# A change to a kernel

A Trainium2 kernel in raw Bass. Each change is traced through the code before it is run; then its result is given, and at the end why.

## The inputs

From the reference program:

~~~python
D_MODEL = 1024
BATCH = 1
SEQ = 128
DEPTH = 1
DEC_BATCH = 1
DEC_SEQ = 512
PAST_LEN = 128
GRID_W = 64
CHUNK = GRID_W
N_HEADS = 4
HEAD_DIM = 256
D_MLSTM = N_HEADS * HEAD_DIM
N_FGROUPS = 4
FGROUP_DIM = 128
D_FOURIER = N_FGROUPS * FGROUP_DIM
N_EXPERTS = 16
N_EGROUPS = 4
EXPERTS_PER_GROUP = N_EXPERTS // N_EGROUPS
TOP_K = 2
D_EXPERT = 512
ALPHA = (2 * DEPTH) ** 0.25
BETA = (8 * DEPTH) ** -0.25
LN_EPS = 1e-6
SPLIT_POINTS = (D_MLSTM, 2 * D_MLSTM, 3 * D_MLSTM, 4 * D_MLSTM, 4 * D_MLSTM + D_FOURIER,
                4 * D_MLSTM + D_FOURIER + D_MODEL, 4 * D_MLSTM + D_FOURIER + 2 * D_MODEL)
GATE_OFFSET = 4 * D_MLSTM + D_FOURIER + 2 * D_MODEL
N_IN = GATE_OFFSET + 4 * N_HEADS
kernel_name = "mlstm_fnet_gated_moe_diffusion_step"
_drawn_inputs = setup_inputs
def setup_inputs(seed: int = 0) -> dict:
    key = jax.random.key(seed)
    ks = jax.random.split(key, 26)
    nrm = lambda k, shape, s: jax.random.normal(k, shape, jnp.float32) * s
    b_in = nrm(ks[8], (DEPTH, N_IN), 0.02)
    f_bias = jax.random.uniform(ks[9], (DEPTH, 2 * N_HEADS), jnp.float32, 3.0, 6.0)
    b_in = b_in.at[:, GATE_OFFSET + 2 * N_HEADS:].add(f_bias)
    return {
        "x_prompt": nrm(ks[0], (BATCH, SEQ, D_MODEL), 1.0),
        "x_sample": nrm(ks[1], (DEC_BATCH, DEC_SEQ, D_MODEL), 1.0),
        "state_C": nrm(ks[2], (DEC_BATCH, DEPTH, 2, N_HEADS, HEAD_DIM, HEAD_DIM), 0.1),
        "state_n": nrm(ks[3], (DEC_BATCH, DEPTH, 2, N_HEADS, HEAD_DIM), 0.1),
        "state_m": nrm(ks[4], (DEC_BATCH, DEPTH, 2, N_HEADS), 1.0),
        "c": nrm(ks[5], (DEC_BATCH, D_MODEL), 1.0),
        "c_ctx": nrm(ks[6], (D_MODEL,), 1.0),
        "w_in": nrm(ks[7], (DEPTH, D_MODEL, N_IN), D_MODEL ** -0.5),
        "b_in": b_in,
        "w_a": nrm(ks[10], (DEPTH, D_MLSTM, D_MODEL), D_MLSTM ** -0.5),
        "w_b": nrm(ks[11], (DEPTH, D_FOURIER, D_MODEL), D_FOURIER ** -0.5),
        "w_out": nrm(ks[12], (DEPTH, D_MODEL, D_MODEL), BETA * D_MODEL ** -0.5),
        "g_head": 1.0 + nrm(ks[13], (DEPTH, D_MLSTM), 0.02),
        "ln1_g": 1.0 + nrm(ks[14], (DEPTH, D_MODEL), 0.02),
        "ln1_b": nrm(ks[15], (DEPTH, D_MODEL), 0.02),
        "ln2_g": 1.0 + nrm(ks[16], (DEPTH, D_MODEL), 0.02),
        "ln2_b": nrm(ks[17], (DEPTH, D_MODEL), 0.02),
        "w_ada": nrm(ks[18], (DEPTH, D_MODEL, 6 * D_MODEL), 0.5 * D_MODEL ** -0.5),
        "b_ada": nrm(ks[19], (DEPTH, 6 * D_MODEL), 0.02),
        "w_router": nrm(ks[20], (D_MODEL, N_EXPERTS), D_MODEL ** -0.5),
        "b_router": nrm(ks[21], (N_EXPERTS,), 0.01),
        "w_gate": nrm(ks[22], (DEPTH, N_EXPERTS, D_MODEL, D_EXPERT), D_MODEL ** -0.5),
        "w_up": nrm(ks[23], (DEPTH, N_EXPERTS, D_MODEL, D_EXPERT), D_MODEL ** -0.5),
        "w_down": nrm(ks[24], (DEPTH, N_EXPERTS, D_EXPERT, D_MODEL), BETA * D_EXPERT ** -0.5),
    }
def setup_inputs(seed=0):
    import zlib
    import numpy as np
    out = dict(_drawn_inputs(seed))
    spreads = {}
    factors = {'state_C': 8.0,
     'state_n': 8.0,
     'state_m': 8.0,
     'g_head': 46.721,
     'ln2_g': 23.254,
     'ln2_b': 23.386,
     'b_router': 19.143}
    for name, (base, spread) in spreads.items():
        noise = np.random.default_rng([zlib.crc32(name.encode()), seed]).standard_normal(out[name].shape)
        drawn = base * np.exp(spread * noise) if base else spread * noise
        out[name] = __import__('jax').numpy.asarray(drawn.astype(out[name].dtype))
    for name, factor in factors.items():
        out[name] = (out[name] * factor).astype(out[name].dtype)
    return out
~~~

## The kernel

This version passes the check below. Parts that the changes do not touch are left out, as marked.

~~~python
from contextlib import ExitStack
import numpy as np
import concourse.bass as bass
from concourse import mybir
F32 = mybir.dt.float32
F32R = mybir.dt.float32r
I32 = mybir.dt.int32
ALU = mybir.AluOpType
ACT = mybir.ActivationFunctionType
AX = mybir.AxisListType.X
P = 128
D = 1024
KT = D // P
TL, TC = 512, 128
T = TL + TC
NT = T // P
NL = TL // P
# ... lines 18 to 44 left out
def build(nc, a):
    ctx = ExitStack()
    with ctx:
# ... lines 48 to 53 left out
        mod_d = nc.dram_tensor("mod_d", (2, 6 * D), F32, kind="Internal").ap()
        h2_d = nc.dram_tensor("h2_d", (P + T, D), F32, kind="Internal").ap()
        y_acc = nc.dram_tensor("y_acc", (P + T, D), F32, kind="Internal").ap()
# ... lines 57 to 65 left out
        r1 = sb("r1", [P, 5184])
        r2 = sb("r2", [P, 8192])
        r3 = sb("r3", [P, 5120])
        zf = z[:, :, :].rearrange("p f t -> p (f t)")
# ... lines 70 to 73 left out
        stack = zf[0:92, 0:P]
        wgate_raw = zf[:, 128:256].rearrange("p (k n) -> p k n", k=KT)
        wgate = zf[:, 256:1280].rearrange("p (k n) -> p k n", k=KT)
        xT = zf[:, 2048:7168].rearrange("p (k t) -> p k t", k=KT)
        h_tmp = [zf[:, 7168 + s * T:7168 + (s + 1) * T] for s in range(2)]
        wgate_hl = at("wgate_hl", [P, 2, KT, P], Z_AT + 4 * 8448)
        ada_first = [w.rearrange("p (k n) -> p k n", k=KT) for w in (r1[:, 0:4096], r3[:, 0:4096])]
        ada_end = [w.rearrange("p (k n) -> p k n", k=KT) for w in (r2[:, 0:2048], r2[:, 2048:4096], zf[:, 15872:17920], zf[:, 17920:19968])]
        ada_ring = [zf[:, 11776 + s * 4096:15872 + s * 4096].rearrange("p (k n) -> p k n", k=KT) for s in range(2)]
        ada_acc = [[zf[:, 19968 + (2 * s + c) * 512:19968 + (2 * s + c + 1) * 512] for c in range(2)] for s in range(2)]
        mod = zf[0:2, 22016:28160]
        ln1_two = [zf[0:2, 19456 + n * D:19456 + (n + 1) * D] for n in range(2)]
        mod_ends = [mod[:, 0:2 * D].rearrange("c (g n) -> c g n", g=2)[:, :, 512 + 256 * n:768 + 256 * n] for n in range(2)]
        gate_i, gate_f, log_f, tmp_g, b_row, m_row, zero_row, bm_row = (zf[0:GR, 28160 + n * T:28160 + (n + 1) * T] for n in range(8))
        w_hl2 = at("w_hl2", [P, 2, 2, KT, P], Z_AT + 4 * 15360)
        vaug = zf[:, ZV * T:ZV * T + NL * H * 257].rearrange("p (t h v) -> p t h v", t=NL, h=H)
        v_ctx = zf[:, ZV * T + NL * H * 257:ZV * T + 5120]
        vaug_ctx = r1[:, 4112:4112 + H * 257].rearrange("p (h v) -> p h v", h=H)
        c0T = r1[:, 0:8 * 2 * 257].rearrange("p (j b v) -> p j b v", j=8, b=2)
# ... lines 93 to 101 left out
        four_a = zf[:, 0:NT * NG * P].rearrange("p (t c g f) -> p t c g f", t=NT, g=NG, c=2)
        four_l = zf[:, ZK * T:ZK * T + 2 * NL * HALF].rearrange("p (c s t) -> p c s t", c=2, s=NL)
        t128_sb = zf[:, ZK * T + 2 * NL * HALF:ZK * T + 2 * NL * HALF + 3 * P]
        U_AT = ZU * T
        four_p = zf[:, U_AT:U_AT + 2 * HALF].rearrange("p (n t) -> p n t", n=2)
        four_q = zf[:, U_AT + 2 * HALF:U_AT + 2 * (HALF + ODD)].rearrange("p (n t) -> p n t", n=2)
        four_pc = zf[:, U_AT + 1024:U_AT + 1280].rearrange("p (n t) -> p n t", n=2)
        four_qc = zf[:, U_AT + 1280:U_AT + 1536].rearrange("p (n t) -> p n t", n=2)
        wb_mid = zf[0:NG, U_AT + 1536:U_AT + 2560]
        wa_sb = r2[:, :].rearrange("p (k n) -> p k n", k=KT)
        K2_AT = ZK * T + 2 * NL * HALF + 3 * P
        wb_near = [zf[:, K2_AT:K2_AT + 1024], zf[:, 4 * T:4 * T + 1024]]
        wb_far = [[zf[:, K2_AT + 1024 + b * 512:K2_AT + 1536 + b * 512] for b in range(2)],
                  [zf[:, K2_AT + 2048:K2_AT + 2560], zf[:, ZV * T + 4112:ZV * T + 4624]]]
        wb_even = r1[:, 0:2048].rearrange("p (n d) -> p n d", n=2)
        wb_odd = r1[:, 2048:4096].rearrange("p (n d) -> p n d", n=2)
        yb_mix = [r3[:, 4096 + s * 512:4608 + s * 512] for s in range(2)]
        wa_lo = at("wa_lo", [P, KT, D], R2_AT)
# ... lines 120 to 122 left out
        wo_raw = [zf[:, n * 8192:n * 8192 + 4096].rearrange("p (k n) -> p k n", k=KT) for n in range(2)]
# ... lines 124 to 127 left out
        xr = r3[:, :].rearrange("p (t d) -> p t d", t=NT)
        rows1 = r2[:, :].rearrange("p (r d) -> p r d", r=8)
        LN_SEEN, FIN_SEEN = 2, 2 + NT
        G1L, G1C, S2L, S2C, H2L, H2C, LN1G, LN1B = range(8)
        h2 = r1[:, 0:5120].rearrange("p (t d) -> p t d", t=NT)
        h2T = [zf[:, 16384 + s * 1024:16384 + (s + 1) * 1024].rearrange("p (k t) -> p k t", k=KT) for s in range(2)]
# ... lines 134 to 148 left out
        const_i = zf[:, 22528:22528 + NC].bitcast(I32)
        const_f = zf[:, 22784:22784 + NC]
# ... lines 151 to 154 left out
        d_hl = at("d_hl", [P, 2, 4, D], R2_AT)
        g_raw, u_raw, d_raw = zf[:, 18432:22528], zf[:, 8192:12288], zf[:, 12288:16384]
        hg = zf[:, 22528:23552]
        hgT_hl = at("hgT_hl", [P, 2, D], R1_AT)
        aT_hl = at("aT_hl", [P, 2, DE], R1_AT + 4 * 2048)
        y_sb = r1[:, 3072:4096]
        act_a = r1[:, 4096:4608]
# ... lines 162 to 168 stand in the diff
        out = [zf[:, (2 * t + 1) * 1024:(2 * t + 2) * 1024] for t in range(NT)]
        fin_junk = zf[:, 10240:11264]
        ident = sb("ident", [P, P])
        mask_neg = sb("mask_neg", [P, 2, P])
        before = sb("before", [P, P])
        pick = sb("pick", [P, 4])
        ones = sb("ones", [P, P])
        zeros = sb("zeros", [P, P])
        row_keep = sb("row_keep", [P, 1])
        neg_keep = sb("neg_keep", [P, 1])
        cols = sb("cols", [P, 92])
# ... lines 180 to 187 left out
        bias_v = dc[:, :, :].rearrange("p j t -> p (j t)")
        v_rest = sb("v_rest", [P, 16])
        ctx_inv = sb("ctx_inv", [P, 16])
        a_col = sb("a_col", [P, NT, GR])
        late = a_col[:, :, :].rearrange("p t g -> p (t g)")
        slot_f, wtok = (late[:, 10 * n:10 * n + 10].rearrange("p (k t) -> p k t", k=2) for n in range(2))
        fin_mean, fin_sq, alpha_rstd = (late[:, 30 + NT * n:30 + NT * n + NT] for n in range(3))
# ... lines 195 to 200 stand in the diff
        bn = sb("bn", [P, 20, 6])
        mv = sb("mv", [P, 20, 2])
        rstd = sb("rstd", [P, 20])
        mv4 = mv[:, :, :].rearrange("p (t h) c -> p t h c", h=H)
        rstd4 = rstd[:, :].rearrange("p (t h) -> p t h", h=H)
        eps_col = sb("eps_col", [P, 1])
        wr_sb = sb("wr_sb", [P, KT, E])
# ... lines 208 to 210 left out
        last_tile = sb("last_tile", [1, E], I32)
        two_banks = [pb(f"bank{n}") for n in range(4)]
        bank = [two_banks[n // 2][:, n % 2 * 512:n % 2 * 512 + 512] for n in range(8)]
# ... lines 214 to 222 left out
        ada_end_full = [sem(f"ada_end_full{s}") for s in range(4)]
# ... lines 224 to 249 left out
        pool_chain = sem("pool_chain")
# ... lines 251 to 304 left out
        x1_ready = sem("x1_ready")
# ... lines 306 to 316 left out
        const_ready = sem("const_ready")
# ... lines 318 to 329 left out
        silu_ready = sem("silu_ready")
        a_ready = sem("a_ready")
        a_turned = sem("a_turned")
        aT_ready = sem("aT_ready")
        down_mm = sem("down_mm")
        y_out = sem("y_out")
        y_stored = sem("y_stored")
# ... lines 337 to 342 stand in the diff
        fin_mm = sem("fin_mm")
        fin_scaled = sem("fin_scaled")
        fin_read = sem("fin_read")
        out_ready = sem("out_ready")
        out_stored = sem("out_stored")
        def tiles_of(eng, e):
            return (eng.value_load(last_tile[0:1, bass.ds(e - 1, 1)], min_val=0, max_val=SLOT_TILES - 1) + 1,
                    eng.value_load(last_tile[0:1, bass.ds(e, 1)], min_val=1, max_val=SLOT_TILES - 1))
# ... lines 351 to 358 left out
        def _(sp):
# ... lines 360 to 364 left out
            def load_raw(src, blk, s):
                sp.dma_start(raw[s].rearrange("p k n -> p (k n)"), src[bass.ds(blk, 1)].rearrange("b p n -> (b p) n")).then_inc(raw_full[s], 16)
            def load_late(m, s):
                sp.dma_start(ada_ring[s].rearrange("p k n -> p (k n)"), a["w_ada_blocks"][bass.ds(m + 4, 1)].rearrange("b p n -> (b p) n")).then_inc(ada_full[s], 16)
            for s, n in enumerate(FIRST_ADA):
                for half in range(2):
                    cols = slice(half * 2048, half * 2048 + 2048)
                    sp.dma_start(ada_first[s].rearrange("p k n -> p (k n)")[:, cols], a["w_ada_blocks"][n][:, cols]).then_inc(ada_first_full[2 * s + half], 16)
            def load_x(n):
                sp.dma_start(xT[:, 4 * n:4 * n + 4, :].rearrange("p k t -> p (k t)"), a["x_cols"][:, n * 4 * T:(n + 1) * 4 * T]).then_inc(xT_loaded[n], 16)
            for s in range(4):
                sp.dma_start(ada_end[s].rearrange("p k n -> p (k n)"), a["w_ada_ends"][s]).then_inc(ada_end_full[s], 16)
# ... lines 377 to 383 left out
            def load_raws(i, late):
                for s in range(2):
                    sp.wait_ge(w_lo, 4 * i + 2 * s - 2)
                    load_raw(a["w_in_blocks"], 2 * i + s, s)
                    if late:
# ... lines 389 to 393 left out
            sp.dma_start(bias_v, a["b_in"][0, ZV * P:ZV * P + D].partition_broadcast(P)).then_inc(ln1_loaded, 16)
            sp.wait_ge(ada_dve, 32 + 16 * LATE_ADA)
            sp.wait_ge(late_mm, LATE_ADA)
            for n, src in enumerate((a["ln1_g"], a["ln1_b"])):
                sp.dma_start(ln1_two[n], src[0, :].partition_broadcast(2)).then_inc(ln1_loaded, 16)
# ... lines 399 to 401 left out
            sp.dma_start(y_acc[P:P + T, :].rearrange("(p r) (c n) -> p (r c) n", p=P, n=P),
                         zeros[:, :].unsqueeze(1).to_broadcast([P, NT * KT, P])).then_inc(h2_stored, 16)
            sp.dma_start(h2_d[0:P, :].rearrange("p (c n) -> p c n", n=P), zeros[:, :].unsqueeze(1).to_broadcast([P, KT, P])).then_inc(h2_stored, 16)
# ... lines 405 to 432 left out
            sp.dma_start(xr[:, 0:NL, :].rearrange("p t d -> p (t d)"), a["x_rows"][:, 0:NL * D]).then_inc(x_loaded, 16)
# ... lines 434 to 436 left out
            for r, src in ((G1L, mod_d[0, 2 * D:3 * D]), (G1C, mod_d[1, 2 * D:3 * D])):
                sp.dma_start(rows1[:, r, :], src.partition_broadcast(P)).then_inc(x_loaded, 16)
            sp.wait_ge(y_gated, KT)
            sp.dma_start(xr[:, NL, :], a["x_rows"][:, NL * D:NT * D]).then_inc(x_loaded, 16)
            for s, rows in enumerate((((S2L, mod_d[0, 4 * D:5 * D]), (H2L, mod_d[0, 3 * D:4 * D]), (LN1G, a["ln1_g"][0, :]), (LN1B, a["ln1_b"][0, :])),
                                      ((S2C, mod_d[1, 4 * D:5 * D]), (H2C, mod_d[1, 3 * D:4 * D])))):
                for r, src in rows:
                    sp.dma_start(rows1[:, r, :], src.partition_broadcast(P)).then_inc(rows1_loaded[s], 16)
            def load_gate_up(e, which=(0, 1)):
                for w, name, full, lo in [((g_raw, "w_gate_rows", wg_full, g_lo), (u_raw, "w_up_rows", wu_full, u_lo))[n] for n in which]:
                    if not (isinstance(e, int) and e == 0):
                        sp.wait_ge(lo, 2 * e)
                    sp.dma_start(w, a[name][bass.ds(e, 1)].rearrange("e p n -> (e p) n")).then_inc(full, 16)
            def load_down(e):
                if not (isinstance(e, int) and e == 0):
                    sp.wait_ge(d_lo, 2 * e)
                sp.dma_start(d_raw, a["w_down_rows"][bass.ds(e, 1)].rearrange("e p n -> (e p) n")).then_inc(wd_full, 16)
# ... lines 454 to 469 left out
            for tt in range(NT):
                sp.dma_start(yt[tt], y_acc[P + tt * P:P + (tt + 1) * P, :]).then_inc(yt_loaded[tt], 16)
# ... lines 472 to 474 left out
            for n in range(2):
                half = slice(n * 512, (n + 1) * 512)
                sp.wait_ge(out_ready, NL + n + 1)
                sp.dma_start(a["y_prompt"][0, :, half], out[NL][:, half]).then_inc(out_stored, 16)
# ... lines 479 to 483 left out
        def _(pool):
            chain = [0]
            def then(ins):
                chain[0] += 1
                ins.then_inc(pool_chain, 1)
                pool.wait_ge(pool_chain, chain[0])
            nc.gpsimd.dma_start(wgate_raw[:, :, :], a["w_in_gates"].rearrange("p (k n) -> p k n", k=KT)).then_inc(misc_loaded, 16)
            then(nc.gpsimd.memset(gbias[:, :], 0.0))
            with nc.allow_non_contiguous_dma(reason="a few words"):
                for kind in range(2):
                    for d in range(2):
                        c = GATE_OFF + 8 * kind + 4 * d
                        nc.gpsimd.dma_start(gbias[32 * d:32 * d + 4, kind:kind + 1], a["b_in"][0, c:c + 4].rearrange("(h o) -> h o", o=1)).then_inc(misc_loaded, 16)
# ... lines 497 to 499 left out
            nc.gpsimd.affine_select(out=ident[:, :], in_=ident[:, :], compare_op=ALU.not_equal, fill=1.0, base=0,
                                    pattern=[[-1, P]], channel_multiplier=1).then_inc(pool_setup, 1)
# ... lines 502 to 504 left out
            for d in range(2):
                m = mask_neg[:, d, :]
                sign = 1 if d == 0 else -1
                nc.gpsimd.affine_select(out=m, in_=m, compare_op=ALU.is_ge, fill=NEG, base=0,
                                        pattern=[[sign, P]], channel_multiplier=-sign).then_inc(pool_setup, 1)
            then(nc.gpsimd.memset(before[:, :], 1.0))
            nc.gpsimd.affine_select(out=before[:, :], in_=before[:, :], compare_op=ALU.is_gt, fill=0.0, base=0,
                                    pattern=[[1, P]], channel_multiplier=-1).then_inc(pool_setup, 1)
            for i in range(4):
                then(nc.gpsimd.memset(pick[:, i:i + 1], 1.0 if i in (0, 3) else 0.0))
            for i in range(EPG):
                then(nc.gpsimd.memset(rev4[:, i:i + 1], float(EPG - i)))
            for i in range(NT):
                then(nc.gpsimd.memset(thresh[:, i:i + 1], float(P * i) if i else -1.0))
            nc.gpsimd.memset(wgate[:, :, :], 0.0).then_inc(pool_setup, 1)
            then(nc.gpsimd.memset(eps_col[:, :], EPS))
            nc.gpsimd.memset(row_keep[:, :], 1.0).then_inc(pool_chain, 1)
            nc.gpsimd.memset(neg_keep[:, :], -1.0).then_inc(pool_chain, 1)
            chain[0] += 2
            pool.wait_ge(pool_chain, chain[0])
# ... lines 525 to 528 left out
            nc.gpsimd.dma_start(y_acc[0:P, :].rearrange("p (c n) -> p c n", n=P), zeros[:, :].unsqueeze(1).to_broadcast([P, KT, P])).then_inc(y_stored, 16)
            pool.wait_ge(hT_ready, KT)
            nc.gpsimd.dma_start(m0_bc[:, :], a["state_m"].rearrange("a b d h -> (a b d h)").partition_broadcast(P)).then_inc(misc_loaded, 16)
            nc.gpsimd.dma_start(wr_sb[:, :, :], a["w_router"].rearrange("(k p) n -> p k n", p=P)).then_inc(misc_loaded, 16)
            nc.gpsimd.dma_start(br_bc[:, :], a["b_router"].partition_broadcast(P)).then_inc(misc_loaded, 16)
            pool.wait_ge(mod_ready, N_ADA + 1)
            nc.gpsimd.dma_start(mod_d, mod).then_inc(mod_stored, 16)
# ... lines 536 to 543 left out
            nc.gpsimd.iota(const_i[:, 0:P], pattern=[[1, P]], base=-P, channel_multiplier=0).then_inc(pool_chain, 1)
            nc.gpsimd.iota(const_i[:, P:P + ROW_TILES], pattern=[[P, ROW_TILES]], base=0, channel_multiplier=0).then_inc(pool_chain, 1)
            nc.gpsimd.iota(const_i[:, P + ROW_TILES:P + 2 * ROW_TILES], pattern=[[1, ROW_TILES]], base=1, channel_multiplier=0).then_inc(pool_chain, 1)
            nc.gpsimd.iota(const_i[:, P + 2 * ROW_TILES:NC - 1], pattern=[[0, 2], [P, NT]], base=P, channel_multiplier=1).then_inc(pool_chain, 1)
            nc.gpsimd.iota(const_i[:, NC - 1:NC], pattern=[[0, 1]], base=0, channel_multiplier=1).then_inc(pool_chain, 1)
            chain[0] += 5
            pool.wait_ge(pool_chain, chain[0])
            nc.gpsimd.tensor_copy(const_f, const_i).then_inc(const_ready, 1)
            pool.wait_ge(table_ready, 1)
            pool.wait_ge(h2_stored, 16 * (NT + 2))
            pool.wait_ge(o_mm, 2 * NT)
            def gather(j):
                nc.gpsimd.tensor_copy(tok_cell[:, :], slot_tok[:, bass.ds(j, 1)]).then_inc(cell_ready, 1)
                pool.wait_ge(cell_ready, j)
                pool.sem_inc(waited, 1)
                nc.gpsimd.indirect_dma_start(hg, None, h2_d, bass.IndirectOffsetOnAxis(ap=tok_cell[:, :], axis=0)).then_inc(hg_full, 16)
            def next_rows(j):
# ... lines 561 to 578 stand in the diff
            with pool.Fori(0, SLOT_TILES - 1) as m:
                with pool.If(m < last_one):
# ... lines 581 to 588 stand in the diff
            A = nc.scalar.activation
            chain = [0]
            def then(ins):
                chain[0] += 1
                ins.then_inc(act_chain, 1)
                act.wait_ge(act_chain, chain[0])
            act.dma_start(mod, a["b_ada"][0, :].partition_broadcast(2)).then_inc(stack_loaded, 16)
            act.wait_ge(cols_ready, 1)
            A(cond[:, :], cols[:, 0:16], ACT.Silu).then_inc(cond_ready, 1)
            def high(full, f, first=False, u=None, w=w_hl):
                if f % 2 == 0:
                    act.wait_ge(raw_full[f // 2], 16 * full)
                if not first:
                    act.wait_ge(w_used, u - 1)
                A(w[:, f % 2, 0], raw[f // 2][:, :, (f % 2) * P:(f % 2 + 1) * P], ACT.Copy).then_inc(w_hi, 1)
            for k in range(KT):
# ... lines 605 to 620 left out
                if k == 5:
                    act.wait_ge(ada_mm, 3)
                    for f in range(2):
                        high(1, f, first=True)
# ... lines 625 to 631 left out
            def z_block(b, last=False, fifth=False, gate=False):
                for f in range(4):
                    act.wait_ge(z_mm, 4 * b + f + 1)
                    first_half = A(z[:, bass.ds(4 * b + f, 1), 0:TH].rearrange("p a t -> p (a t)"), bank[2 * (f % 2)][:, 0:TH], ACT.Sigmoid if gate else ACT.Identity,
                                   bias=cols[:, bass.ds(16 + 4 * b + f, 1)])
                    if not gate:
                        first_half.then_inc(z_out, 1)
                    else:
                        act.wait_ge(w_used, 4 * b + f + 1)
                        A(z[:, bass.ds(4 * b + f, 1), TH:T].rearrange("p a t -> p (a t)"), bank[2 * (f % 2) + 1][:, 0:TH], ACT.Sigmoid,
                          bias=cols[:, bass.ds(16 + 4 * b + f, 1)]).then_inc(z_out, 1)
# ... lines 643 to 765 left out
            for tt in range(NT + 2):
# ... lines 767 to 775 left out
                if tt == 0:
                    act.wait_ge(rows1_loaded[0], 16 * 4)
                    A(rows1[:, LN1B, :], rows1[:, LN1B, :], ACT.Copy, scale=ALPHA).then_inc(ln1b_scaled, 1)
# ... lines 779 to 794 left out
            def store_y(n):
                act.wait_ge(down_mm, n)
                act.wait_ge(y_stored, 16 * n)
                weight = slot_w[:, bass.ds(n - 1, 1)]
                A(y_sb[:, 0:512], bank[5][:, :], ACT.Copy, scale=weight).then_inc(y_out, 1)
                A(y_sb[:, 512:D], bank[6][:, :], ACT.Copy, scale=weight).then_inc(y_out, 1)
            def step(j, e, first=False, last_of_expert=False, last_of_all=False, split=False):
                act.wait_ge(gate_mm, j + 1)
                if not first:
                    act.wait_ge(a_ready, j)
                A(silu_g, bank[0][:, :], ACT.Silu).then_inc(silu_ready, 1)
                if not first:
                    aT_high(j)
                if last_of_expert:
                    split_high(g_hl, g_raw, wg_full, g_hi, e + 1)
                if split:
# ... lines 811 to 819 stand in the diff
                    act.wait_ge(up_mm, j + 1)
                    split_high(u_hl, u_raw, wu_full, u_hi, e + 1)
                if not first:
                    store_y(j)
            def split_down(e):
                if isinstance(e, int) and e == E - 1:
                    act.wait_ge(u_lo, 2 * E)
# ... lines 827 to 829 left out
            def expert(e, lo, last, first=False):
                ahead = not (isinstance(e, int) and e == E - 1)
                only = last
                with act.If(lo < last):
                    step(lo, e, first=first)
# ... lines 835 to 838 left out
                    if first:
                        last = first_last(act, least=1)
                    step(last, e, last_of_expert=ahead, last_of_all=not ahead)
                with act.If(only < lo + 1):
                    step(lo, e, first=first, last_of_expert=ahead, last_of_all=not ahead, split=not ahead)
# ... lines 844 to 849 left out
            then(A(slot_w[:, 0:ROW_TILES], bank[6][:, 0:ROW_TILES], ACT.Copy))
            expert(0, 0, last, first=True)
# ... lines 852 to 858 left out
            for tt in range(NT):
                y = two_banks[(tt + 1) % 4][:, :]
                act.wait_ge(fin_mm, tt + 1)
                then(A(fin_junk, y, ACT.Identity, scale=-1.0 / D, accum_out=fin_mean[:, tt:tt + 1]))
                then(A(fin_junk, y, ACT.Square, bias=fin_mean[:, tt:tt + 1], accum_out=fin_sq[:, tt:tt + 1]))
                A(rstd[:, tt:tt + 1], fin_sq[:, tt:tt + 1], ACT.Sqrt, scale=1.0 / D, bias=eps_col[:, 0:1]).then_inc(std_ready, 1)
        @block.tensor
        def _(pe):
            MM = nc.tensor.matmul
# ... lines 868 to 873 left out
            def three(dst, sta, mov, start, stop):
                MM(dst, sta(0), mov(0), start=start, stop=False)
                MM(dst, sta(0), mov(1), start=False, stop=False)
                return MM(dst, sta(1), mov(0), start=False, stop=stop)
            def turn_mod(ks):
                for k in ks:
                    for kind in range(2):
                        n = 8 * kind + k
# ... lines 882 to 884 left out
            for s in range(2):
                pe.wait_ge(ada_first_full[2 * s], 16)
                for k in range(4):
                    MM(bank[s][0:2, :], cond_k[:, k, :], ada_first[s][:, k, :], start=(k == 0), stop=False)
            pe.wait_ge(pool_setup, 7)
            for s in range(2):
                pe.wait_ge(ada_dve, 8 * s + 8)
                for c in range(2):
                    last = MM(bank[s][0:2, :], pick[:, 2 * c:2 * c + 2], ada_acc[s][c], start=False, stop=(c == 1))
# ... lines 894 to 896 left out
            def end_ada(s, b, half):
                pe.wait_ge(ada_end_full[s], 16)
                for k in range(KT):
                    last = MM(bank[b][0:2, half * 256:half * 256 + 256], cond_k[:, k, :], ada_end[s][:, k, :], start=(k == 0), stop=(k == KT - 1))
# ... lines 901 to 904 left out
            for c in range(2):
                last = MM(bank[0][0:2, 0:256], pick[:, 2 * c:2 * c + 2], ada_acc[0][c][:, 0:256], start=(c == 0), stop=(c == 1))
# ... lines 907 to 962 left out
            for n in range(2 * NT):
                src = (gate_i, bm_row)[n // NT]
# ... lines 965 to 983 left out
            def ctx_nums(d):
                for h in range(H):
                    MM(bank[4 + h][:, 0:257], dc[:, 4 * d + h, :], vaug_ctx[:, h, :], start=True, stop=True).then_inc(ctx_num_mm, 1)
# ... lines 987 to 1145 left out
            def router(tt):
# ... lines 1147 to 1153 left out
                for k in range(KT):
                    pe.wait_ge(h2T_ready, 2 * tt + k // 4 + 1)
                    last = MM(bank[4][:, tt * E:(tt + 1) * E], h2T[tt % 2][:, k, :], wr_sb[:, k, :], start=(k == 0), stop=(k == KT - 1))
# ... lines 1157 to 1183 left out
            def spin(count, b):
                for _ in range(count):
                    MM(bank[b][:, 0:P], before[:, :], ones[:, :], start=True, stop=True)
            spin(20, 6)
            pe.wait_ge(routing_in, 1)
            for t in range(1, NT + 1):
                MM(bank[5][:, t * E:(NT + 1) * E], ones_r[:, :], chosen_r[:, 0:(NT + 1 - t) * E], start=(t == 1), stop=False)
            MM(bank[5][:, E:NT * E], before_r[:, :], chosen_r[:, E:NT * E], start=False, stop=False)
            last = MM(bank[5][:, 0:E], before_r[:, :], chosen_r[:, 0:E], start=False, stop=True)
            last.then_inc(routing_mm, 1)
            spin(24, 6)
            pe.wait_ge(routing_in, 2)
            for n in range(2 * NT):
                last = MM(bank[7][:, 0:ROW_TILES], in_row_r[:, n, :], in_tile_r[:, n, :], start=(n == 0), stop=(n == 2 * NT - 1))
# ... lines 1198 to 1216 left out
            def down(n, e, end=False):
                aT = aT_end if end else aT_hl
                hl = d_end if isinstance(e, int) and e == E - 1 else d_hl
                pe.wait_ge(aT_ready, n)
                for b in range(2):
                    for f in range(4):
                        if b == 0 and f % 2 == 0:
                            pe.wait_ge(d_lo, 2 * e + f // 2 + 1)
                        last = three(bank[(0 if end else 5) + b][:, :], lambda n: aT[:, n, f * P:(f + 1) * P], lambda n: hl[:, n, f, b * 512:(b + 1) * 512], f == 0, f == 3)
                    if end or b == 1:
# ... lines 1227 to 1238 left out
                    turn_rows(j + 1)
                pe.wait_ge(silu_ready, j + 1)
                down(j, e_before)
            pe.wait_ge(table_ready, 1)
            pe.wait_ge(slots_ready, 1)
            last = first_last(pe)
            pe.wait_ge(routing_in, 3)
# ... lines 1246 to 1252 stand in the diff
            turn_rows(1)
            with pe.Fori(1, MAX_TILES) as t:
                with pe.If(t < last + 1):
                    step(t, 0, 0)
            with pe.Fori(1, E - 1) as e:
                lo, last = tiles_of(pe, e)
                step(lo, e, e - 1)
# ... lines 1260 to 1264 left out
            with pe.If(last < lo + 1):
                step(lo, E - 1, E - 2, last_of_all=True)
                down(last + 1, E - 1, end=True)
            with pe.If(lo < last):
                step(lo, E - 1, E - 2)
                with pe.Fori(1, MAX_TILES - 1) as t:
                    with pe.If(lo + t < last):
# ... lines 1272 to 1291 stand in the diff
                last.then_inc(fin_mm, 1)
        @block.vector
        def _(dve):
            V = nc.vector
            chain = [0]
            def then(ins):
                chain[0] += 1
                ins.then_inc(dve_chain, 1)
                dve.wait_ge(dve_chain, chain[0])
            dve.wait_ge(cols_turned, 1)
            V.tensor_copy(cols[:, :], bank[7][:, 0:92]).then_inc(cols_ready, 1)
            def low(u, f, w=w_hl):
                dve.wait_ge(w_hi, u + 1)
                V.tensor_tensor(w[:, f % 2, 1], raw[f // 2][:, :, (f % 2) * P:(f % 2 + 1) * P], w[:, f % 2, 0].bitcast(F32), ALU.subtract).then_inc(w_lo, 1)
            def h_low(k):
                dve.wait_ge(h_hi, k + 1)
                V.tensor_tensor(hT_lo[:, k, :], h_tmp[k % 2], hT_hi[:, k, :].bitcast(F32), ALU.subtract).then_inc(hT_ready, 1)
            made = [0]
            def partial(accs, w, ks, first):
                for k in ks:
                    for c in range(2):
                        col = cond[:, 8 * c + k:8 * c + k + 1]
                        if k == first:
# ... lines 1315 to 1319 left out
            def mod_cols(lo, hi, n):
# ... lines 1321 to 1323 left out
                chain[0] += 1
                V.tensor_scalar_add(mcols[:, 8 + lo:8 + hi, :], turned[:, 8 + lo:8 + hi, :], 1.0).then_inc(mcols_ready, 1)
                dve.wait_ge(dve_chain, chain[0])
# ... lines 1327 to 1348 left out
            dve.wait_ge(ada_end_full[0], 16)
# ... lines 1350 to 1358 left out
            V.tensor_tensor(wgate_hl[:, 1], wgate, wgate_hl[:, 0].bitcast(F32), ALU.subtract).then_inc(wgate_lo, 1)
# ... lines 1360 to 1372 left out
            def late_half(m, s, full, half):
                if half == 0:
                    dve.wait_ge(ada_full[s], 16 * full)
                for k in range(4 * half, 4 * half + 4):
# ... lines 1377 to 1383 left out
            def late_mod(m, s):
                dve.wait_ge(late_mm, m + 1)
                rows = mod[:, bass.ds(512 * m + 2048, 512)]
# ... lines 1387 to 1416 left out
            def z_block(b, last=False, late=False, first=False, fourth=False, gate=False):
                for f in range(4):
                    if not gate:
                        dve.wait_ge(w_used, 4 * b + f + 1)
                        V.tensor_tensor(z[:, bass.ds(4 * b + f, 1), TH:T].rearrange("p a t -> p (a t)"), bank[2 * (f % 2) + 1][:, 0:TH],
                                        cols[:, bass.ds(16 + 4 * b + f, 1)].to_broadcast([P, TH]), ALU.add).then_inc(z_out2, 1)
# ... lines 1423 to 1511 left out
            def masked(q):
                d = q % 2
                dve.wait_ge(m_mm, q + 1)
                V.tensor_tensor(md.rearrange("p (b t) -> p b t", b=NL), bank[4][:, :].rearrange("p (b t) -> p b t", b=NL),
                                mask_neg[:, d, :].unsqueeze(1).to_broadcast([P, NL, P]), ALU.add).then_inc(md_ready, 1)
# ... lines 1517 to 1602 left out
            def wa_low(m):
                dve.wait_ge(w_hi, NZ + m + 1)
                V.tensor_tensor(wa_lo[:, :, m * P:(m + 1) * P], wa_sb[:, :, m * P:(m + 1) * P], wa_hi[m % 3][:, :, :].bitcast(F32), ALU.subtract).then_inc(w_lo, 1)
            def yin_low(k):
                dve.wait_ge(yin_hi_done, k + 1)
                V.tensor_tensor(yin_lo[:, k, :], z[:, ZO + k, :], yin_hi[:, k, :].bitcast(F32), ALU.subtract).then_inc(yin_lo_done, 1)
# ... lines 1609 to 1619 left out
            def wo_low(n, k):
                dve.wait_ge(wo_hi_done, n * KT + k + 1)
                V.tensor_tensor(wo_lo[n][:, k, :], wo_raw[n][:, k, :], wo_hi[n][:, k, :].bitcast(F32), ALU.subtract).then_inc(wo_lo_done, 1)
            def low_merged(m):
                dve.wait_ge(merged_hi_done, m + 1)
                V.tensor_tensor(merged_lo[:, m, :], z[:, ZGA + m, :], merged_hi[:, m, :].bitcast(F32), ALU.subtract).then_inc(merged_lo_done, 1)
            for m in range(KT):
# ... lines 1627 to 1630 left out
                V.tensor_tensor(mix[:, TL - 1:HALF - 1:-1], mix[:, 1:HALF - 1], bank[bb][:, HALF:TL], ALU.subtract).then_inc(dve_chain, 1)
# ... lines 1632 to 1645 left out
            def projected(n, tt):
                i = n * NT + tt
                half = slice(n * 512, (n + 1) * 512)
# ... lines 1649 to 1651 left out
                V.scalar_tensor_tensor(out=xr[:, tt, half], in0=xr[:, tt, half], scalar=ALPHA, in1=o[:, :], op0=ALU.mult, op1=ALU.add).then_inc(o_out, 1)
# ... lines 1653 to 1661 left out
            for tt in range(NT):
# ... lines 1663 to 1668 left out
                V.tensor_scalar_add(rstd[:, tt:tt + 1], mv[:, tt, 1:2], EPS).then_inc(var_ready, 1)
# ... lines 1670 to 1672 left out
                for n in range(2):
                    half = slice(n * 512, (n + 1) * 512)
                    h = h2[:, tt, half]
                    V.scalar_tensor_tensor(out=h, in0=h, scalar=rstd[:, tt:tt + 1], in1=rows1[:, H2L + c, half], op0=ALU.mult, op1=ALU.add).then_inc(h2_ready, 1)
            def split_low(hl, w, hi, lo, e, halves=range(2)):
                n = hl.shape[2] // 2
                for b in halves:
                    dve.wait_ge(hi, 2 * e + b + 1)
                    V.tensor_tensor(hl[:, 1, b * n:(b + 1) * n], w[:, b * 2048:(b + 1) * 2048].rearrange("p (k n) -> p k n", k=n),
                                    hl[:, 0, b * n:(b + 1) * n].bitcast(F32), ALU.subtract).then_inc(lo, 1)
# ... lines 1683 to 1688 left out
            V.tensor_tensor(prob[:, :, :], prob[:, :, :], rs[:, 0, 0:NT].unsqueeze(2).to_broadcast([P, NT, E]), ALU.subtract).then_inc(soft_in, 1)
# ... lines 1690 to 1692 left out
            then(V.tensor_tensor(prob[:, :, :], prob[:, :, :], rs[:, 0, 0:NT].unsqueeze(2).to_broadcast([P, NT, E]), ALU.mult))
            def wide(n):
                return rs[:, n, :].unsqueeze(2).to_broadcast([P, NT * EG, EPG])
            def groups(t):
                return t.rearrange("p t (g e) -> p (t g) e", g=EG)
            rev = rev4[:, :].unsqueeze(1).to_broadcast([P, NT * EG, EPG])
            pg = groups(prob[:, :, :])
            R = [groups(rt[:, n]) for n in range(6)]
            def first_max(values, top, mask, key):
                then(V.tensor_reduce(rs[:, top, :], values, AX, ALU.max))
                then(V.tensor_tensor(mask, values, wide(top), ALU.is_equal))
                then(V.tensor_tensor(mask, mask, rev, ALU.mult))
                then(V.tensor_reduce(rs[:, key, :], mask, AX, ALU.max))
                then(V.tensor_tensor(mask, mask, wide(key), ALU.is_equal))
# ... lines 1707 to 1712 left out
            rev_g = rev4[:, :].unsqueeze(1).to_broadcast([P, NT, EG])
            top_bc = rs[:, 5, 0:NT].unsqueeze(2).to_broadcast([P, NT, EG])
            then(V.tensor_reduce(rs[:, 5, 0:NT], by_group, AX, ALU.max))
            then(V.tensor_tensor(mask_g, by_group, top_bc, ALU.is_equal))
            then(V.tensor_tensor(mask_g, mask_g, rev_g, ALU.mult))
            then(V.tensor_reduce(rs[:, 5, 0:NT], mask_g, AX, ALU.max))
            then(V.tensor_tensor(mask_g, mask_g, top_bc, ALU.is_equal))
# ... lines 1720 to 1723 left out
            V.tensor_scalar_mul(alpha_rstd[:, :], rstd[:, 0:NT], ALPHA).then_inc(dve_chain, 1)
            chain[0] += 2
            dve.wait_ge(routing_mm, 1)
            dve.wait_ge(dve_chain, chain[0])
            cnt = bank[5][:, NT * E:(NT + 1) * E]
            then(V.tensor_tensor(cnt5[:, :, :], cnt.unsqueeze(2).to_broadcast([P, E, NT]), thresh[:, :].unsqueeze(1).to_broadcast([P, E, NT]), ALU.is_gt))
            then(V.tensor_reduce(est[:, 0, :], cnt5[:, :, :], AX, ALU.add))
            then(V.tensor_tensor_scan(est[:, 1, :], est[:, 0, :], est[:, 3, :], 0.0, ALU.add, ALU.add))
            then(V.tensor_tensor(est[:, 2, :], est[:, 1, :], est[:, 0, :], ALU.subtract))
            then(V.tensor_scalar_mul(est[:, 2, :], est[:, 2, :], float(P)))
            then(V.tensor_tensor(rt[:, 3], bank[5][:, 0:NT * E].rearrange("p (t e) -> p t e", t=NT), est[:, 2, :].unsqueeze(1).to_broadcast([P, NT, E]), ALU.add))
# ... lines 1735 to 1739 left out
            def by_slot(row, n):
                return row.unsqueeze(1).to_broadcast([P, 2 * NT, n])
            def along(col, n):
                return col.unsqueeze(2).to_broadcast([P, 2 * NT, n])
            dve.wait_ge(const_ready, 1)
            then(V.tensor_tensor(tile_ge, along(slots, ROW_TILES), by_slot(tile_first, ROW_TILES), ALU.is_ge))
            then(V.tensor_reduce(tile_f, tile_ge, AX, ALU.add))
            then(V.scalar_tensor_tensor(out=row_f, in0=tile_f, scalar=-float(P), in1=slots, op0=ALU.mult, op1=ALU.add))
            then(V.tensor_tensor(in_tile, along(tile_f, ROW_TILES), by_slot(tile_next, ROW_TILES), ALU.is_equal))
            V.tensor_tensor(in_tile_r[:, :, :], in_tile, along(tok_f, ROW_TILES), ALU.mult).then_inc(dve_chain, 1)
            chain[0] += 1
            V.tensor_tensor(in_row_r[:, :, :], along(row_f, P), by_slot(row_less, P), ALU.is_equal).then_inc(routing_in, 1)
            dve.wait_ge(dve_chain, chain[0])
# ... lines 1753 to 1755 left out
            V.tensor_scalar(slot_tok[:, 0:ROW_TILES], bank[7][:, 0:ROW_TILES], own_row, None, ALU.max).then_inc(table_ready, 1)
# ... lines 1757 to 1762 left out
            def rows_low(j):
                for n in range(2):
                    dve.wait_ge(rows_hi, 2 * j + n + 1)
                    V.tensor_tensor(hgT_hl[:, 1, n * 512:(n + 1) * 512], bank[2 + n][:, :], hgT_hl[:, 0, n * 512:(n + 1) * 512].bitcast(F32), ALU.subtract).then_inc(hgT_ready, 1)
# ... lines 1767 to 1770 left out
            def aT_low(n, hl=aT_hl):
                dve.wait_ge(aT_hi, n)
                V.tensor_tensor(hl[:, 1, :], bank[4][:, :], hl[:, 0, :].bitcast(F32), ALU.subtract).then_inc(aT_ready, 1)
# ... lines 1774 to 1779 left out
            def step(j, e, first=False, last_of_expert=False, last_of_all=False, split=False):
                if not first:
                    aT_low(j)
                if last_of_expert:
                    split_low(g_hl, g_raw, g_hi, g_lo, e + 1)
                product(j)
                if split:
                    split_down(e, halves=(0,))
                if last_of_all:
# ... lines 1789 to 1794 stand in the diff
                    split_low(u_hl, u_raw, u_hi, u_lo, e + 1)
            def expert(e, lo, last, first=False):
                ahead = not (isinstance(e, int) and e == E - 1)
                only = last
                with dve.If(lo < last):
                    step(lo, e, first=first)
                    split_down(e)
                    with dve.Fori(1, MAX_TILES - 1) as t:
                        with dve.If(lo + t < last):
                            step(lo + t, e)
                    if first:
                        last = first_last(dve, least=1)
                    step(last, e, last_of_expert=ahead, last_of_all=not ahead)
                with dve.If(only < lo + 1):
                    step(lo, e, first=first, last_of_expert=ahead, last_of_all=not ahead, split=not ahead)
                    if ahead:
                        split_down(e)
            dve.wait_ge(slots_ready, 1)
            last = first_last(dve)
# ... lines 1814 to 1837 stand in the diff
                V.scalar_tensor_tensor(out=out[tt], in0=two_banks[(tt + 1) % 4][:, :], scalar=fin_mean[:, tt:tt + 1], in1=rows2[:, LN2G, :], op0=ALU.add, op1=ALU.mult).then_inc(fin_read, 1)
                dve.wait_ge(fin_read, tt + 1)
                for half in ((slice(0, D),) if tt < NT - 1 else (slice(0, 512), slice(512, D))):
                    V.scalar_tensor_tensor(out=out[tt][:, half], in0=out[tt][:, half], scalar=rstd[:, tt:tt + 1], in1=rows2[:, LN2B, half], op0=ALU.mult, op1=ALU.add).then_inc(out_ready, 1)
_INS = ["x_prompt", "x_sample", "state_C", "state_n", "state_m", "c", "c_ctx", "w_in", "b_in", "w_a", "w_b", "w_out",
        "g_head", "ln1_g", "ln1_b", "ln2_g", "ln2_b", "w_ada", "b_ada", "w_router", "b_router", "w_gate", "w_up", "w_down"]
_OUTS = [("y_prompt", (1, TC, D)), ("y_sample", (1, TL, D)), ("new_C", (1, 1, 2, H, HD, HD)), ("new_n", (1, 1, 2, H, HD)),
         ("new_m", (1, 1, 2, H))]
def kernel(**inputs):
# ... lines 1847 to 1850 left out
    arrays["w_b"] = np.ascontiguousarray(arrays["w_b"].reshape(1, NG, FD, D)[:, :, [*range(64), 64, *range(127, 64, -1)]].reshape(1, NG * FD, D))
# ... lines 1852 to 1866 left out
    arrays["x_rows"] = np.ascontiguousarray(x_all.reshape(NT, P, D).transpose(1, 0, 2).reshape(P, NT * D))
    arrays["w_gate_rows"] = by_partition(arrays.pop("w_gate"), DE)
    arrays["w_up_rows"] = by_partition(arrays.pop("w_up"), DE)
    arrays["w_down_rows"] = by_partition(arrays.pop("w_down"), D)
    args = {n: nc.dram_tensor(n, v.shape, F32, kind="ExternalInput").ap() for n, v in arrays.items()}
    for n, shape in _OUTS:
        args[n] = nc.dram_tensor(n, shape, F32, kind="ExternalOutput").ap()
# ... lines 1874 to 1876 left out
~~~

## The check

Each version is built for the chip and then run in the instruction-level simulator with its race detector on. The run must end, and the outputs must be finite and agree with the reference within bounds. A version can fail by a data race, a semaphore race, a deadlock, NaN or inf, wrong values, a read of memory that it has not written, or a refusal by the build. The simulator fills memory that was never written with NaN and refuses most reads of bytes that still belong to an earlier tile.

## Change 1, to the kernel above

~~~diff
--- before.py
+++ after.py
@@ -162,7 +162,10 @@
         silu_g = r1[:, 4608:5120]
         d_end = at("d_end", [P, 2, 4, D], Z_AT + 4 * 8192)
         aT_end = at("aT_end", [P, 2, DE], Z_AT + 4 * 23552)
-        y_end = r1[:, 2048:3072]
+        y_end = [r1[:, 2048:3072], r1[:, 0:1024]]
+        sel_i = zf[:, 16384:16384 + P].bitcast(I32)
+        sel_row = zf[:, 16512:16512 + P]
+        sel = [zf[:, 16640 + t * P:16640 + (t + 1) * P] for t in range(NT)]
         rows2 = zf[:, 25088:29184].rearrange("p (r d) -> p r d", r=4)
         G2L, G2C, LN2G, LN2B = range(4)
         yt = [zf[:, 2 * t * 1024:(2 * t + 1) * 1024] for t in range(NT)]
@@ -195,6 +198,7 @@
         slot_tok = late[:, 50:80].bitcast(I32)
         tok_cell, add_cell = (late[:, 82 + n:83 + n].bitcast(I32) for n in range(2))
         slot_w = late[:, 84:116]
+        end_tok, end_w = late[:, 116:117], late[:, 117:118]
         em_col = sb("em_col", [P, NT, GR])
         w_col = sb("w_col", [P, 8])
         den = sb("den", [P, 4])
@@ -337,6 +341,7 @@
         rows2_loaded = sem("rows2_loaded")
         end_out = sem("end_out")
         yt_loaded = [*ada_first_full, ada_end_full[0]]
+        norm_rows_loaded = ada_end_full[1]
         slot_w_mm = sem("slot_w_mm")
         add_cell_ready = sem("add_cell_ready")
         all_added = sem("all_added")
@@ -561,18 +566,19 @@
                 pool.wait_ge(hg_full, 16 * j)
                 pool.wait_ge(hg_turned, 2 * j)
                 gather(j)
-            def add_rows(m, end=False):
+            def add_rows(m):
                 pool.wait_ge(y_stored, 16 * m + 16)
                 nc.gpsimd.tensor_copy(add_cell[:, :], slot_tok[:, bass.ds(m, 1)]).then_inc(add_cell_ready, 1)
                 pool.wait_ge(add_cell_ready, m + 1)
-                if end:
-                    pool.wait_ge(end_out, 2)
-                else:
-                    pool.wait_ge(y_out, 2 * m + 2)
+                pool.wait_ge(y_out, 2 * m + 2)
                 pool.sem_inc(waited, 1)
-                nc.gpsimd.indirect_dma_start(y_acc, bass.IndirectOffsetOnAxis(ap=add_cell[:, :], axis=0), y_end if end else y_sb, None,
+                nc.gpsimd.indirect_dma_start(y_acc, bass.IndirectOffsetOnAxis(ap=add_cell[:, :], axis=0), y_sb, None,
                                              compute_op=ALU.add).then_inc(y_stored, 16)
             nc.gpsimd.indirect_dma_start(hg, None, h2_d, bass.IndirectOffsetOnAxis(ap=slot_tok[:, 0:1], axis=0)).then_inc(hg_full, 16)
+            nc.gpsimd.iota(sel_i, pattern=[[1, P]], base=P, channel_multiplier=0).then_inc(pool_chain, 1)
+            chain[0] += 1
+            pool.wait_ge(pool_chain, chain[0])
+            nc.gpsimd.tensor_copy(sel_row, sel_i).then_inc(const_ready, 1)
             last_one = last_of_all(pool)
             for j in range(1, 3):
                 next_rows(j)
@@ -581,8 +587,7 @@
                     with pool.If(m + 2 < last_one):
                         next_rows(m + 3)
                     add_rows(m)
-            add_rows(last_one, end=True)
-            pool.wait_ge(y_stored, 16 * last_one + 32)
+            pool.wait_ge(y_stored, 16 * last_one + 16)
             pool.sem_inc(all_added, 1)
         @block.scalar
         def _(act):
@@ -811,9 +816,10 @@
                     split_down(e)
                 if last_of_all:
                     aT_high(j + 1, aT_end)
-                    for r, src in ((G2L, mod_d[0, 5 * D:6 * D]), (G2C, mod_d[1, 5 * D:6 * D]),
-                                   (LN2G, a["ln2_g"][0, :]), (LN2B, a["ln2_b"][0, :])):
+                    for r, src in ((G2L, mod_d[0, 5 * D:6 * D]), (G2C, mod_d[1, 5 * D:6 * D])):
                         act.dma_start(rows2[:, r, :], src.partition_broadcast(P)).then_inc(rows2_loaded, 16)
+                    for r, src in ((LN2G, a["ln2_g"][0, :]), (LN2B, a["ln2_b"][0, :])):
+                        act.dma_start(rows2[:, r, :], src.partition_broadcast(P)).then_inc(norm_rows_loaded, 16)
                 else:
                     rows_high(j + 1)
                 if last_of_expert:
@@ -1246,7 +1252,6 @@
             for n in range(2 * NT):
                 last_w = MM(bank[6][:, 0:ROW_TILES], in_row_r[:, n, :].bitcast(F32), in_tile_w[:, n, :], start=(n == 0), stop=(n == 2 * NT - 1))
             last_w.then_inc(slot_w_mm, 1)
-            spin(10, 5)
             turn_rows(0)
             project(bank[0], g_hl, g_lo, 0, rows=0).then_inc(gate_mm, 1)
             project(bank[1], u_hl, u_lo, 0).then_inc(up_mm, 1)
@@ -1272,20 +1277,27 @@
                         step(lo + t, E - 1, E - 1)
                 step(last, E - 1, E - 1, last_of_all=True)
                 down(last + 1, E - 1, end=True)
-            pe.wait_ge(x1_ready, NT)
+            pe.wait_ge(x1_ready, 2 * NT)
             def residual(tt):
                 for n in range(2):
                     MM(two_banks[(tt + 1) % 4][:, n * 512:n * 512 + 512], ident[:, :], xr[:, tt, n * 512:n * 512 + 512], start=True, stop=False)
+            def end_rows(tt):
+                for n in range(2):
+                    MM(two_banks[(tt + 1) % 4][:, n * 512:n * 512 + 512], sel[tt], y_end[tt // NL][:, n * 512:n * 512 + 512], start=False, stop=False)
             residual(0)
             pe.wait_ge(std_ready, FIN_SEEN + 1)
             residual(1)
             residual(2)
-            pe.wait_ge(end_out, 2)
+            pe.wait_ge(end_out, 3)
             residual(3)
+            for tt in range(NL):
+                end_rows(tt)
             for tt in range(NT):
                 if tt == NT - 1:
+                    pe.wait_ge(end_out, 4)
                     pe.wait_ge(fin_read, 1)
                     residual(tt)
+                    end_rows(tt)
                 pe.wait_ge(fin_scaled, tt + 1)
                 for n in range(2):
                     last = MM(two_banks[(tt + 1) % 4][:, n * 512:n * 512 + 512], ident[:, :], yt[tt][:, n * 512:n * 512 + 512], start=False, stop=True)
@@ -1789,6 +1801,8 @@
                     aT_low(j + 1, aT_end)
                 else:
                     rows_low(j + 1)
+                if first:
+                    residual_rows(range(3, NT))
                 if split:
                     split_down(e, halves=(1,))
                 if last_of_expert:
@@ -1814,24 +1828,35 @@
             rows_low(0)
             split_low(u_hl, u_raw, u_hi, u_lo, 0, halves=(1,))
             dve.wait_ge(ln1b_scaled, 1)
-            for tt in range(NT):
-                x = xr[:, tt, :]
-                then(V.scalar_tensor_tensor(out=x, in0=x, scalar=mv[:, tt, 0:1], in1=rows1[:, LN1G, :], op0=ALU.subtract, op1=ALU.mult))
-                V.scalar_tensor_tensor(out=x, in0=x, scalar=alpha_rstd[:, tt:tt + 1], in1=rows1[:, LN1B, :], op0=ALU.mult, op1=ALU.add).then_inc(x1_ready, 1)
-            dve.wait_ge(x1_ready, NT)
+            def residual_rows(tiles):
+                for tt in tiles:
+                    x = xr[:, tt, :]
+                    V.scalar_tensor_tensor(out=x, in0=x, scalar=mv[:, tt, 0:1], in1=rows1[:, LN1G, :], op0=ALU.subtract, op1=ALU.mult).then_inc(x1_ready, 1)
+                    dve.wait_ge(x1_ready, 2 * tt + 1)
+                    V.scalar_tensor_tensor(out=x, in0=x, scalar=alpha_rstd[:, tt:tt + 1], in1=rows1[:, LN1B, :], op0=ALU.mult, op1=ALU.add).then_inc(x1_ready, 1)
+                dve.wait_ge(x1_ready, 2 * tiles[-1] + 2)
+            residual_rows(range(0, 3))
             expert(0, 0, last, first=True)
             with dve.Fori(1, E - 1) as e:
                 lo, last = tiles_of(dve, e)
                 expert(e, lo, last)
             lo, last = tiles_of(dve, E - 1)
             expert(E - 1, lo, last)
+            dve.wait_ge(const_ready, 2)
+            then(V.tensor_copy(end_tok, slot_tok[:, bass.ds(last, 1)]))
+            then(V.tensor_copy(end_w, slot_w[:, bass.ds(last, 1)]))
+            for tt in range(NT):
+                V.tensor_scalar(sel[tt], sel_row, float(tt * P), end_tok, ALU.add, ALU.is_equal)
+            dve.wait_ge(rows2_loaded, 32)
             for n in range(2):
+                half = slice(n * 512, n * 512 + 512)
                 dve.wait_ge(down_mm, last + 1 + n)
-                V.tensor_tensor(y_end[:, n * 512:n * 512 + 512], bank[n][:, :], slot_w[:, bass.ds(last, 1)].to_broadcast([P, 512]), ALU.mult).then_inc(end_out, 1)
-            dve.wait_ge(rows2_loaded, 64)
+                for kind in range(2):
+                    V.scalar_tensor_tensor(out=y_end[kind][:, half], in0=bank[n][:, :], scalar=end_w, in1=rows2[:, G2L + kind, half], op0=ALU.mult, op1=ALU.mult).then_inc(end_out, 1)
             for tt in range(NT):
                 dve.wait_ge(yt_loaded[tt], 32)
                 V.tensor_tensor(yt[tt], yt[tt], rows2[:, G2L if tt < NL else G2C, :], ALU.mult).then_inc(fin_scaled, 1)
+            dve.wait_ge(norm_rows_loaded, 48)
             for tt in range(NT):
                 dve.wait_ge(std_ready, FIN_SEEN + tt + 2)
                 then(V.reciprocal(rstd[:, tt:tt + 1], rstd[:, tt:tt + 1]))
~~~

### Trace

1. The hunks in order.
 - Views: `y_end` becomes two tiles, `r1[:, 2048:3072]` and `r1[:, 0:1024]`; `sel_i`, `sel_row` and `sel` take `zf` words 16384 to 17280.
 - `end_tok, end_w` take `late` 116 and 117.
 - `norm_rows_loaded` is `ada_end_full[1]`.
 - Pool: `add_rows` loses its `end` form; a new iota and copy build `sel_row`, raising `const_ready`.
 - Pool tail: the last add goes; the wait is `16 * last_one + 16`.
 - ACT: the LN2 rows now count on `norm_rows_loaded`.
 - PE: `spin(10, 5)` goes; `x1_ready` is waited at `2 * NT`; `end_rows` is added; the `end_out` waits are 3 and 4.
 - DVE: `residual_rows` is split into tiles 0 to 2 and tiles 3 to 4.
 - DVE tail: `end_tok`, `end_w`, `sel`, four `end_out` writes, and waits at 32 and 48.

2. Do the new `r1` words collide? `hgT_hl` is 2*1024 words at `R1_AT`, so r1 0:2048, and `y_end[1]` lies on its first half. The last reader is the gate/up projection of the last tile on PE. DVE writes `y_end[1]` after `dve.wait_ge(down_mm, last + 1 + n)`, and that increment comes from a later PE matmul. The Trainium skill (TensorE page) says MATMULs complete in program order, so the read is over. `y_end[0]` lies on `aT_hl` as before, and `down(last)` precedes `down(last + 1, end=True)` on PE. Closed.

3. The `zf` words 16384:17280: `d_end` starts at 8192 and holds 2*4*1024 = 8192 words, so it ends at 16384. `g_raw` starts at 18432. `h2T` covered 16384:18432, but its reads by `router` precede the routing that leads to `table_ready`, which Pool has waited for. Some views in lines 134 to 148 and 151 to 154 are left out, so an overlap with those cannot be tested.

4. `late` columns: `slot_w` is 84:116, so 116 and 117 are next. `late` has NT*GR columns; GR covers at least 32+4 = 36 rows by the `gbias[32 * d:32 * d + 4]` layout, giving 180. Closed.

5. `sel_row`: the iota increments `pool_chain`, Pool waits, and the copy then raises `const_ready` from 1 to 2. DVE waits `const_ready, 2` before the `sel` writes, and the earlier wait at 1 can be met only by the first copy, since the second comes later on Pool. Values: `sel_row` = 128 + i, plus `tt * P`, compared with `end_tok`. A token row in tile tt of `y_acc[P + tt*P...]` matches exactly one column; padding slots, held at `own_row` by the max, are below 128 if that is the partition number, and match none. `V.tensor_copy(end_tok, ...)` converts int32 to fp32, exact at this size, and `then` waits for it. `sel[tt]` as the stationary operand gives sel.T @ y_end, which scatters slots to tokens.

6. Arithmetic: before, the last tile was added into `y_acc`, then scaled by G2. Now `y_end[kind]` = bank * `end_w` * G2 and is added in PSUM, with kind 0 for tiles 0 to 3 and kind 1 for tile 4 (`tt // NL`). The sum is the same. `scalar_tensor_tensor` has one PSUM tensor input; the rows are in SBUF. Legal.

7. Pool tail: the initial zero store gives `y_stored` 16. With adds m = 0..last_one-1, the total is 16 + 16*last_one, the value waited for. For last_one = 20: 336 = 336. Closed.

8. `norm_rows_loaded`: 16 from the early `ada_end` load, plus 2*16 = 48, the value waited for. `rows2_loaded` has two DMAs, 32. Both demand the full sum, so no partial count of a DMA passes. Closed.

9. `x1_ready`: tile tt makes 2tt+1 then 2tt+2. Tiles 0, 1, 2 reach 6; tiles 3, 4 reach 10. `if first: residual_rows(range(3, NT))` is in `step`, called with `first=True` once in each of two exclusive If branches, so it runs once. PE waits 10. Both writes of a tile are separated by a wait. Closed.

10. The removed `spin(10, 5)` wrote only bank 5 with throwaway products. No printed wait counted on it.

11. Do the `end_out` counts cover the readers and the PSUM banks? DVE order:
 - n = 0, kind 0: reads `bank[0]`, `end_out` 1.
 - n = 0, kind 1: reads `bank[0]`, 2.
 - n = 1, kind 0: reads `bank[1]`, 3.
 - n = 1, kind 1: reads `bank[1]`, 4.

 PE waits `pe.wait_ge(end_out, 3)`. At 3, both halves of `y_end[0]` are written, so `end_rows(0..3)`, which read `y_end[0]`, have their data; `sel` was written earlier on the in-order DVE queue. `end_rows(4)` waits for 4.

12. What else does PE do after that wait? `residual(3)` writes `two_banks[(3+1)%4]` = `two_banks[0]`, at columns 0:512 and 512:1024. With `bank[n] = two_banks[n // 2][:, n % 2 * 512:...]`, these are `bank[0]` and `bank[1]`. The n = 1 matmul, `start=True`, overwrites `bank[1]`. The fourth DVE instruction, `in0=bank[n][:, :]` with n = 1 and kind = 1, still reads `bank[1]` when `end_out` is 3; it finishes only at 4. No wait stands between: PE's next one on `end_out` is `pe.wait_ge(end_out, 4)` in the `tt == NT - 1` trip, after `residual(3)` and `end_rows(3)`. In the old code the wait was for 2 of 2, so both reads were finished. Here the count serves the `y_end[0]` bytes and not the bank's readers.

13. Could another edge order them? The DVE's fourth instruction does not wait for PE beyond `down_mm`, already met, and PE's `x1_ready` and `std_ready` waits precede it. None does. The Trainium skill (PSUM page) says TensorE writing and VectorE reading one bank and quadrant at the same time is a `PSUM_COLLISION`. The DVE instruction starts around the time PE is released, and one 512-column fp32 matmul on `bank[0]` separates the release from the `bank[1]` write. The overlap in time is likely, and the missing order is there on every path.

14. Other banks: `residual(0)`, `(1)`, `(2)` use banks 2 to 7, placed before the wait as before. `residual(4)` reuses `two_banks[1]` after `fin_read` 1. `end_rows` uses `start=False` onto the residual's group. Closed.

15. Weighing: counts, values and SBUF views close where printed. One fault stands: `residual(3)` on `bank[1]` against the DVE read for `y_end[1]`, second half, unordered. No deadlock or semaphore mismatch precedes it. The forecast is a data race on PSUM bank 1, reported by the race detector before any wrong value in `y_prompt` is compared.

Verdict before the run: it fails with a data race (chance of passing: 4 in 100).

### Result

The version failed with a data race.

~~~text
PsumBankConflict: PSUM bank conflict (core 0): PE WRITE(bank0) and the earlier DVE READ(bank0) both use PSUM bank 1, partitions 0-31, and nothing orders them: the earlier instruction is DVE instruction #989 and engine PE is only synchronized with DVE instructions through #988.
Prior Instruction I-8600 : DVE TensorScalarPtr out=[dt.float32@r1_set+512:[[5184, 128], [1, 512]]] in=[dt.float32@bank0_set+512:[[1024, 128], [1, 512]], dt.float32@a_col_set+117:[[180, 128], [1, 1]], dt.float32@z_set+26624:[[33280, 128], [1, 512]]] op0=AluOpType.mult reverse0=False op1=AluOpType.mult reverse1=False apply_transpose=False is_tensor_scalar_addr=False is_scalar_tensor_tensor=True is_tensor_tensor_scan=False negate_second_output=False  update:S[end_out]++1
Current Instruction I-6603 :  PE Matmult out=[dt.float32@bank0_set+512:[[1024, 128], [1, 512]]] in=[dt.float32@r3_set+3584:[[5120, 128], [1, 512]], dt.float32@ident_set:[[128, 128], [1, 128]]] start_tensor_calc=True stop_tensor_calc=False tile_size=(128, 128) tile_position=(0, 0) 
~~~

## Trying a fix

Step 12 found this fault: the message's DVE instruction #989 is the fourth `end_out` write, still reading bank 1, while the PE matmul of `residual(3)` writes it, synchronized only through #988. A repair must put the fourth count before `residual(3)`; tiles 0 to 2 can keep starting at three. `yt[4]` likely needs an edge too.

~~~diff
--- before.py
+++ after.py
@@ -474,4 +474,6 @@
             sp.wait_ge(all_added, 1)
             for tt in range(NT):
+                if tt == NT - 1:
+                    sp.wait_ge(end_out, 4)
                 sp.dma_start(yt[tt], y_acc[P + tt * P:P + (tt + 1) * P, :]).then_inc(yt_loaded[tt], 16)
             for tt in range(NL):
@@ -1290,10 +1292,11 @@
             residual(2)
             pe.wait_ge(end_out, 3)
+            for tt in range(NL - 1):
+                end_rows(tt)
+            pe.wait_ge(end_out, 4)
             residual(3)
-            for tt in range(NL):
-                end_rows(tt)
+            end_rows(3)
             for tt in range(NT):
                 if tt == NT - 1:
-                    pe.wait_ge(end_out, 4)
                     pe.wait_ge(fin_read, 1)
                     residual(tt)
~~~

Count 4 ends both DVE reads of bank 1 before PE overwrites it; tiles 0 to 2 use banks 2 to 7. `yt[4]`, at 8192:9216, overlaps `d_end`; the dropped end add had tied `all_added` to its readers, so SP now waits for count 4. No `end_out` write depends on that load, so no cycle arises. Left-out SP waits and tail values remain the risk, a moderate one. Chance of passing: 84 in 100.

The patched version passed the check.

The pass confirms that with the fourth `end_out` count placed before `residual(3)` the program runs cleanly in the simulator; it was not run on a chip. That wait cures the fault. `end_rows(0)` to `end_rows(2)` still start at three; `residual(3)` gives up its overlap with the fourth read. The SP wait was not tested alone and guesses at left-out lines; count 3 would already put both `down` halves behind it.

## Why change 1 failed

The rule comes from the Trainium skill's PSUM page: a TensorE write must not meet a VectorE read in one bank and quadrant, and the hardware does not arbitrate. A chip run has no order here either, so harm is likely whenever the two overlap (not run). The kernel before the change waited for `end_out` 2 of 2, which covered both of its readers.

The trace in hindsight. The forecast was right, by the right cause. Step 12 decided it; step 11 supplied the increment order and step 13 excluded another edge. Step 13's overlap in time is an estimate, not run.

Step 3 left views in omitted lines untested; the patched version keeps the `sel` addresses and passes, which settles them for the simulator.

The message names no second fault, but "One fault stands" in step 15 is not secured. Step 7 closed the Pool tail by its count alone: `all_added` used to follow `end_out` 2 and so the last `down`, and with the change it does not. The load of `yt[4]` into `d_end` may therefore have lost its order against that `down`. The SP waits that would decide it are in left-out lines. The patched version adds a wait there, so its pass does not show whether the wait was needed.

To carry over. When one counter serves both a result's consumer and the reuse of the PSUM bank it was read from, and a change adds more reads of that bank per result, recount which increment marks the last reader before the bank is overwritten.
